# A change to a kernel

A Trainium2 kernel in raw Bass. Each change is traced through the code before it is run; then its result is given, and at the end why.

## The inputs

From the reference program:

~~~python
D_MODEL = 1024
BATCH = 1
SEQ = 256
DEPTH = 2
GRID_W = 64
CTX_LEN = 256
N_MIXERS = 2
N_HYENA = (DEPTH + N_MIXERS - 1) // N_MIXERS
N_MLSTM = DEPTH // N_MIXERS
N_SUB = 3
N_MOD = 3 * N_SUB
D_FF = 2816
NORM_EPS = 1e-6
POS_BASE = 10000.0
HY_ORDER = 2
HY_SHORT = 3
HY_EMB = 33
HY_BANDS = (HY_EMB - 1) // 2
HY_FILT_HIDDEN = 64
HY_DECAY_SLOW = -math.log(1e-2) / 1.5
HY_DECAY_FAST = -math.log(1e-2) / 0.3
ML_INNER = 2 * D_MODEL
ML_HEADS = 4
ML_HEAD_DIM = ML_INNER // ML_HEADS
ML_QKV_BLOCK = 4
ML_CONV = 3
ML_CHUNK = 64
ML_NORM_EPS = 1e-5
ML_FGATE_BIAS_LO = 3.0
ML_FGATE_BIAS_HI = 6.0
kernel_name = 'hyena_mlstm_macaron_dit'
~~~

The reference program's inputs, by name, type and shape:

~~~text
x: float32 [1, 256, 1024]
c: float32 [1, 1024]
ctx: float32 [1, 256, 1024]
c_ctx: float32 [1024]
ada_w: float32 [2, 1024, 9216]
ada_b: float32 [2, 9216]
norm_g: float32 [2, 3, 1024]
final_g: float32 [1024]
ffn_w_in: float32 [2, 2, 1024, 5632]
ffn_w_out: float32 [2, 2, 2816, 1024]
hy_w_in: float32 [1, 1024, 3072]
hy_b_in: float32 [1, 3072]
hy_conv_w: float32 [1, 3, 3072]
hy_conv_b: float32 [1, 3072]
hy_f_w1: float32 [1, 33, 64]
hy_f_b1: float32 [1, 64]
hy_f_w2: float32 [1, 64, 64]
hy_f_b2: float32 [1, 64]
hy_f_w3: float32 [1, 64, 4096]
hy_f_b3: float32 [1, 4096]
hy_f_freq: float32 [1, 2, 64]
hy_log_decay: float32 [1, 2, 2, 1024]
hy_skip: float32 [1, 2, 1024]
hy_w_out: float32 [1, 1024, 1024]
hy_b_out: float32 [1, 1024]
ml_w_up: float32 [1, 1024, 4096]
ml_conv_w: float32 [1, 3, 2048]
ml_conv_b: float32 [1, 2048]
ml_w_q: float32 [1, 512, 4, 4]
ml_w_k: float32 [1, 512, 4, 4]
ml_w_v: float32 [1, 512, 4, 4]
ml_w_gate: float32 [1, 6144, 16]
ml_b_gate: float32 [1, 16]
ml_norm_g: float32 [1, 2048]
ml_skip: float32 [1, 2048]
ml_w_down: float32 [1, 2048, 1024]
~~~

## The kernel

This version passes the check below. Parts that the changes do not touch are left out, as marked.

~~~python
import math
from contextlib import ExitStack
import numpy as np
import concourse.bass as bass
from concourse import mybir
F32 = mybir.dt.float32
F32R = mybir.dt.float32r
ALU = mybir.AluOpType
ACT = mybir.ActivationFunctionType
P = 128
D = 1024
KT = D // P
CTX = 256
LAT = 256
TOK = CTX + LAT
# ... lines 16 to 21 left out
INNER = 2 * D
HEADS = 4
DH = INNER // HEADS
HT = DH // P
IT = INNER // P
FILT = 64
# ... lines 28 to 34 left out
G_HYIN, G_HYOUT, G_MLUP, G_MLDN = 33, 45, 115, 131
# ... lines 36 to 46 left out
def build(nc, dram):
    at, n_vec = column_places()
    with ExitStack() as ctx:
# ... lines 50 to 57 left out
        def sem(name):
            return ctx.enter_context(nc.semaphore(name))
# ... lines 60 to 78 left out
        ident = fixed("ident", [P, P])
# ... lines 80 to 85 left out
        def col(name, i=0, n=1):
            return vec[:, at[name] + i:at[name] + i + n]
# ... lines 88 to 120 left out
        xs = over("xs", [P, IT, LAT], scr_at + 16384)
# ... lines 122 to 125 left out
        zs = over("zs", [P, IT, LAT], scr_at + 32768)
        row_i = over("row_i", [P, 2, TOK], tmp_at)
        row_f = over("row_f", [P, 2, TOK], tmp_at + 4096)
        row_c = over("row_c", [P, 2, TOK], ada_at)
# ... lines 130 to 136 left out
        ht = [over(f"ht{j}", [P, INNER], act_at + 8192 + 16384 * j) for j in range(2)]
        pt = over("pt", [P, 2, 4, P], act_at + 16384)
        pc = over("pc", [P, TOK], act_at + 20480)
        acols = over("acols", [P, 256], act_at + 22528)
        ym = over("ym", [P, IT, LAT], scr_at)
        out_sb = over("out_sb", [P, KT, LAT], scr_at)
        ps = ctx.enter_context(nc.psum_tensor("ps", [P, 8, 512], F32))
        s_const, s_tok, s_pos = sem("const_loaded"), sem("tokens_loaded"), sem("pos_loaded")
        s_mlp, s_w3, s_decay, s_fdft = sem("mlp_loaded"), sem("w3_loaded"), sem("decay_loaded"), sem("filter_dft_loaded")
        s_dft, s_bdt, s_mask, s_out = sem("dft_loaded"), sem("gate_w_loaded"), sem("mask_loaded"), sem("out_stored")
        w_loaded = [sem("w_loaded0"), sem("w_loaded1")]
        w_hi_done, w_lo_done, w_used = sem("w_hi_done"), sem("w_lo_done"), sem("w_used")
        ada_loaded = [sem("ada_loaded0"), sem("ada_loaded1")]
        ada_used, ada_evac, ada_cols, ada_mods = sem("ada_used"), sem("ada_evac"), sem("ada_cols"), sem("ada_mods")
        cond_zero, cond_ready = sem("cond_zero"), sem("cond_ready")
        h_ready, sq_ready, ss_done, std_ready = sem("h_ready"), sem("sq_ready"), sem("ss_done"), sem("std_ready")
        rstd_ready, diag_ready, rb_ready = sem("rstd_ready"), sem("diag_ready"), sem("rb_ready")
        tn_ready, uhi_ready, u_ready = sem("tn_ready"), sem("uhi_ready"), sem("u_ready")
        sq_added, in_free = sem("sq_added"), sem("in_free")
        coef_ready, silu_done, mul_done = sem("coef_ready"), sem("silu_done"), sem("mul_done")
        in_hi, in_lo, y_done = sem("in_hi"), sem("in_lo"), sem("y_done")
        f_pe, f_act, f_dve = sem("filter_pe"), sem("filter_act"), sem("filter_dve")
        pad_zero, pad_ready, conv_step = sem("pad_zero"), sem("pad_ready"), sem("conv_step")
        t_done, t_evac, fwd_done, fwd_evac = sem("t_done"), sem("t_evac"), sem("fwd_done"), sem("fwd_evac")
        pw_done, inv_done, z_done, hy_step = sem("pw_done"), sem("inv_done"), sem("z_done"), sem("hy_step")
        comb_step = sem("comb_step")
        masked = sem("masked")
        bd_loaded = [sem("bd_loaded0"), sem("bd_loaded1")]
        xm_ready, xc_step, xc_ready, xs_done = sem("xm_ready"), sem("xc_step"), sem("xc_ready"), sem("xs_done")
        kq_done, kq_evac, v_done, v_evac, qkv_done = (
            sem("kq_done"), sem("kq_evac"), sem("v_done"), sem("v_evac"), sem("qkv_done"))
        sc_done, sc_evac, z_evac = sem("sc_done"), sem("sc_evac"), sem("z_evac")
        sel_done, row_act, row_dve = sem("sel_done"), sem("row_act"), sem("row_dve")
        rcol_done, rcol_ready, bc_done, a_dve, a_exp = (
# ... lines 171 to 184 stand in the diff
        ACT_F = {s: i + 1 for i, s in enumerate(
            ["sin0", "sin1", "decay0", "window0"]
            + [f"{s}{u + (s in ('decay', 'window'))}" for u in range(4)
               for s in ("squares", "decay", "window", "re", "im", "sums") if u < 3 or s not in ("decay", "window")]
            + ["std"])}
        DVE_F = {s: i + 1 for i, s in enumerate(
            ["ones_row"] + [f"arg{g}_{k}" for g in range(2) for k in range(7)]
            + [f"{s}{u}" for u in range(4) for s in ("taps", "sum", "diff", "half", "all")] + ["rstd"])}
        A_STEPS = 9
        R = slice(0, HEADS)
        block = ctx.enter_context(nc.Block())
        @block.sync
        def _(sp):
# ... lines 198 to 203 left out
            def load_pairs(g, n):
                with sp.Fori(0, n) as i:
# ... lines 206 to 213 left out
            sp.dma_start(ident[:], dram["ident"]).then_inc(s_const, 16)
# ... lines 215 to 248 left out
            sp.wait_ge(out_ready, KT)
# ... lines 250 to 252 left out
        def _(pool):
# ... lines 254 to 262 left out
            pool.wait_ge(row_dve, ROW["g"])
            for it in range(8):
                hd, jt = it // 2, it % 2
                pool.wait_ge(sc_evac, hd + 1)
                pool.tensor_tensor(score_b[:, hd, jt], score[:, hd, jt, LATC], mask[:, 1, jt], ALU.mult).then_inc(masked, 1)
                pool.wait_ge(masked, 2 * it + 1)
                pool.tensor_tensor(score[:, hd, jt, LATC], score[:, hd, jt, LATC], mask[:, 0, jt],
                                   ALU.mult).then_inc(masked, 1)
        @block.scalar
        def _(act):
            def split_w(g, i=0):
                if g >= N_BLOCKS:
                    return
                act.wait_ge(w_loaded[g % 2], 16 * (g // 2 + 1) + 16 * i)
                if g >= 2:
                    act.wait_ge(w_used, g - 1 + 2 * i)
                act.activation(w_hi[:, g % 2, :], w_raw[:, g % 2, :], ACT.Copy).then_inc(w_hi_done, 1)
            def squares(n, cols):
                act.activation(col("warm"), col("one"), ACT.Sqrt)
                for m in range(KT):
# ... lines 283 to 288 left out
                act.activation(cols4[:, 0, 0:w], ps[:, 0, 0:w], ACT.Sqrt, bias=col("eps_norm")).then_inc(std_ready, 1)
            def affine(n, cols):
                act.wait_ge(ada_mods, ADA_PAIRS * n + 2)
                for k in range(KT):
                    act.wait_ge(tn_ready, 8 * n + k + 1)
                    for c, cd in SEQS:
                        if c.start >= cols.start:
                            last = act.activation(act_hi[:, k, c], tn[:, k % 4, c], ACT.Identity,
                                                  bias=mods[:, 24 * n + k, cd:cd + 1])
                    last.then_inc(uhi_ready, 1)
            def ffn_in(f, cols, first_out):
                g0 = G_FFN[f]
                def step(p, i=0):
# ... lines 302 to 305 left out
                    split_w(g0 + 2 * p + 2, i)
                    if p == NFI - 1:
                        first_out()
                    split_w(g0 + 2 * p + 3, i)
                step(0)
                with act.Fori(0, NFI - 2) as i:
                    step(1, i)
                step(NFI - 1)
            def out_proj(o, cols, src, first_ready):
                g0, nb = OUT_BLOCKS[o], OUT_N[o]
                def split_in(b, i=0):
                    if b < 2:
# ... lines 318 to 323 stand in the diff
                    split_w(g0 + b + 2, i)
                    if b + 2 < nb:
                        split_in(b + 2, i)
                def first():
# ... lines 328 to 334 stand in the diff
                            step(1, i)
                    for b in range(2 * loops, nb - 1):
                        step(b)
                return first, rest
            act.wait_ge(s_mlp, 32)
            act.wait_ge(cond_zero, 1)
            act.activation(cond_pad[:, :, 0:2], col("cond", 0, 16).rearrange("p (k c) -> p k c", c=2),
# ... lines 342 to 345 left out
            def windows(u):
# ... lines 347 to 349 left out
                act.activation(e, e, ACT.Exp).then_inc(f_act, 1)
# ... lines 351 to 353 left out
                for dr in range(2):
                    for t in range(2):
                        last = act.activation(window[:, dr, t], e[:, dr], ACT.Exp, scale=col("neg_t", t))
# ... lines 357 to 376 left out
            act.activation(rnorm[:], rnorm[:], ACT.Sqrt, bias=col("eps_filt")).then_inc(f_act, 1)
# ... lines 378 to 389 left out
            def hy_in(j, i=0):
                for t in range(2):
# ... lines 392 to 398 left out
                    act.activation(pad[:, t, :, 1:257],
                                   ps[:, 2 * (j % 2) + t, :].rearrange("p (s n) -> p s n", s=2), ACT.Identity,
                                   bias=vec[:, bass.ds(at["hy_b_in"] + tile + 4 * i, 1)]).then_inc(pad_ready, 1)
# ... lines 402 to 422 left out
            split_w(G_FFN[1] + 1)
            ffn(1, 2, ALLC)
            affine(3, ALLC)
            split_w(G_FFN[2] + 1)
            ffn(2, 3, ALLC)
            affine(4, ALLC)
            split_w(G_MLUP + 1)
            for j in range(8):
                for t in range(2):
# ... lines 432 to 434 left out
                    if t == 0:
                        act.wait_ge(w_used, G_MLUP + j + 1)
# ... lines 437 to 441 left out
                split_w(G_MLUP + j + 2)
# ... lines 443 to 445 left out
                for t in range(2):
                    tile = 2 * j + t
                    act.wait_ge(kq_done, tile + 1)
                    act.activation(q_head[:, tile % HT, :], ps[:, 5, 0:LAT], ACT.Copy)
                    act.activation(k_head[:, tile % HT, :], ps[:, 4, :], ACT.Copy).then_inc(kq_evac, 1)
# ... lines 451 to 472 stand in the diff
                z_step(3, i)
            act.wait_ge(row_dve, ROW["m"])
            act.activation(row_c[R], row_d[R], ACT.Exp, scale=-1.0).then_inc(row_act, 1)
            act.wait_ge(rcol_done, 1)
            act.activation(acols[:, 0:16], ps[:, 6, 0:16], ACT.Copy, scale=-1.0)
            act.activation(acols[:, 16:32], ps[:, 6, 16:32], ACT.Copy).then_inc(rcol_ready, 1)
            act.wait_ge(rcol_ready, 1)
            def weights(it):
                hd, jt = it // 2, it % 2
# ... lines 482 to 484 left out
                for dr in range(2):
                    c = (dr * 2 + jt) * HEADS + hd
                    act.activation(pd[it % 2][:, dr, :], ps[:, 4 - 2 * (hd % 2) + dr, :], ACT.Exp,
                                   bias=acols[:, c:c + 1]).then_inc(a_exp, 1)
            def values(it):
# ... lines 490 to 495 stand in the diff
                    values(it - 2)
                if it < 7:
                    weights(it + 1)
                act.wait_ge(pt_done, it + 1)
                if it >= 2:
# ... lines 501 to 513 stand in the diff
            affine(5, LATC)
            split_w(G_FFN[3] + 1)
            ffn(3, 5, LATC)
        @block.vector
        def _(dve):
            def split_w(g, i=0):
                if g >= N_BLOCKS:
                    return
                dve.wait_ge(w_hi_done, g + 1 + 2 * i)
                dve.tensor_tensor(w_lo[:, g % 2, :], w_raw[:, g % 2, :], w_hi[:, g % 2, :].bitcast(F32),
                                  ALU.subtract).then_inc(w_lo_done, 1)
# ... lines 525 to 529 left out
            def ada_bias(q):
                dve.wait_ge(ada_cols, q + 1)
                b = vec[:, bass.ds(at["ada_b"] + 4 * q, 4)].rearrange("p (a b) -> p a b", b=1)
                dve.tensor_tensor(mods[:, bass.ds(4 * q, 4), :], ps[:, 5, 0:8].rearrange("p (a b) -> p a b", b=2),
                                  b.to_broadcast([P, 4, 2]), ALU.add).then_inc(ada_mods, 1)
            def coefs(n):
                dve.wait_ge(ada_mods, ADA_PAIRS * (n + 1))
                g = col("norm_g", 8 * n, 8).rearrange("p (a b) -> p a b", b=1).to_broadcast([P, KT, 2])
                dve.scalar_tensor_tensor(coef_a[:, n], mods[:, 24 * n + 8:24 * n + 16, :], 1.0, g,
                                         ALU.add, ALU.mult).then_inc(coef_ready, 1)
                dve.tensor_scalar(coef_g[:, n], mods[:, 24 * n + 16:24 * n + 24, :], 1.0 if n % 3 == 1 else 0.5,
                                  None, ALU.mult).then_inc(coef_ready, 1)
            def norm(n, cols, final=False, pair=None):
                w = (cols.stop - cols.start) // P
                if n > 0:
                    split_w(NORM_BLOCKS[n])
                dve.wait_ge(std_ready, n + 1)
                dve.reciprocal(cols4[:, 1, 0:w], cols4[:, 0, 0:w]).then_inc(rstd_ready, 1)
                dve.wait_ge(rstd_ready, n + 1)
                for t in range(w):
                    last = dve.tensor_scalar(diag[:, t, :], ident[:], cols4[:, 1, t:t + 1], None, ALU.mult)
# ... lines 551 to 562 left out
                for k in range(KT):
                    if final:
                        dve.scalar_tensor_tensor(out_sb[:, k, :], h[:, k, cols], col("final_g", k), ps[:, 6, cols],
                                                 ALU.mult, ALU.mult).then_inc(out_ready, 1)
# ... lines 567 to 581 left out
            def add_squares(n, m, cols):
# ... lines 583 to 585 left out
                dve.tensor_tensor(sq_sum[:, cols], sq[:, 0, cols] if m == 1 else sq_sum[:, cols],
                                  sq[:, m % 2, cols], ALU.add).then_inc(sq_added, 1)
            def ffn_in(f, cols, first_out, q0=0, n_ada=0):
                g0 = G_FFN[f]
                def step(p, i=0, ada=False):
# ... lines 591 to 597 left out
                    dve.tensor_tensor(hidden[:, bass.ds(2 * p + 2 * i, 2), cols], silu_g[:, :, cols],
                                      ps[:, 2:4, cols], ALU.mult).then_inc(mul_done, 1)
                    split_w(g0 + 2 * p + 3, i)
# ... lines 601 to 603 left out
                if n_ada > 1:
                    with dve.Fori(0, n_ada - 1) as i:
                        step(1, i, True)
                first = max(n_ada, 1)
                if first < NFI - 1:
                    with dve.Fori(0, NFI - 1 - first) as i:
                        step(first, i)
                step(NFI - 1)
            def out_proj(o, cols):
                g0, nb = OUT_BLOCKS[o], OUT_N[o]
                def split_in(b, src, i=0):
                    dve.wait_ge(in_hi, IN_BEFORE[o] + b + 1 + 2 * i)
                    s = 2 * (b % 2)
                    dve.tensor_tensor(act_lo[:, s:s + 2, cols], src(b, i), act_hi[:, s:s + 2, cols].bitcast(F32),
                                      ALU.subtract).then_inc(in_lo, 1)
                if o == 1:
                    src = lambda b, i: hyp[:, 2 * b:2 * b + 2, :]
                elif o == 4:
                    src = lambda b, i: ym[:, bass.ds(2 * b + 4 * i, 2), :]
                else:
                    src = lambda b, i: hidden[:, bass.ds(2 * b + 4 * i, 2), cols]
                def step(b, i=0):
                    split_w(g0 + b + 2, i)
                    if b + 2 < nb:
                        split_in(b + 2, src, i)
                def first():
                    split_in(0, src)
                    split_in(1, src)
# ... lines 632 to 638 stand in the diff
                            step(1, i)
                    for b in range(2 * loops, nb - 2):
                        step(b)
                    dve.wait_ge(coef_ready, 2 * o + 2)
                    for m in range(KT):
                        dve.wait_ge(y_done, 8 * o + m + 1)
                        for c, cd in SEQS:
                            if c.start >= cols.start:
                                last = dve.scalar_tensor_tensor(h[:, m, c], ps[:, m, c], coef_g[:, o, m, cd:cd + 1],
                                                                h[:, m, c], ALU.mult, ALU.add)
# ... lines 649 to 651 left out
                    add_squares(o + 1, KT - 1, cols)
# ... lines 653 to 667 left out
            for stage in range(2):
                n = DVE_F[f"arg{stage}_0"] - 1
                dve.wait_ge(f_pe, PE_F[f"mlp{stage}"])
                bias = col("f_b1" if stage == 0 else "f_b2")[0:FILT]
                dve.tensor_scalar(X, ps[0:FILT, 2, 0:256], bias, col("f_freq", stage)[0:FILT],
                                  ALU.add, ALU.mult).then_inc(f_dve, 1)
                dve.wait_ge(f_dve, n + 1)
                dve.tensor_scalar(N, X, 1.0 / two_pi, magic, ALU.mult, ALU.add).then_inc(f_dve, 1)
                dve.wait_ge(f_dve, n + 2)
                dve.tensor_scalar(N, N, magic, None, ALU.subtract).then_inc(f_dve, 1)
                dve.wait_ge(f_dve, n + 3)
                dve.scalar_tensor_tensor(X, N, -c1, X, ALU.mult, ALU.add).then_inc(f_dve, 1)
                dve.wait_ge(f_dve, n + 4)
                dve.scalar_tensor_tensor(X, N, -c2, X, ALU.mult, ALU.add).then_inc(f_dve, 1)
                dve.wait_ge(f_dve, n + 5)
                dve.scalar_tensor_tensor(X, N, -c3, X, ALU.mult, ALU.add).then_inc(f_dve, 1)
# ... lines 684 to 688 left out
            for u in range(4):
# ... lines 690 to 701 left out
                dve.tensor_tensor(fsd[:, 0], fk[:, 0], fk[:, 1], ALU.add).then_inc(f_dve, 1)
                dve.tensor_tensor(fsd[:, 1], fk[:, 0], fk[:, 1], ALU.subtract).then_inc(f_dve, 1)
# ... lines 704 to 707 left out
                dve.tensor_tensor(fsq[:, 0], fsq[:, 0], fsq[:, 1], ALU.add).then_inc(f_dve, 1)
                dve.wait_ge(f_dve, DVE_F[f"half{u}"])
                dve.tensor_tensor(fsq[:, 0, 0], fsq[:, 0, 0], fsq[:, 0, 1], ALU.add).then_inc(f_dve, 1)
# ... lines 711 to 716 left out
                if u < 2:
                    for m in range(4 * u, 4 * u + 4):
                        dve.tensor_tensor(h[:, m, LATC], h[:, m, LATC], pos[:, m, :], ALU.add).then_inc(h_ready, 1)
# ... lines 720 to 724 left out
            dve.reciprocal(rnorm[:], rnorm[:]).then_inc(f_dve, 1)
# ... lines 726 to 731 left out
            def conv(dst, t, w0, wn, b0, tile, i, per, step_sem):
# ... lines 733 to 735 left out
                dve.tensor_scalar(dst, pad[:, t, :, 1:257], c(w0 + wn), c(b0), ALU.mult, ALU.add).then_inc(step_sem, 1)
                dve.wait_ge(step_sem, n + 1)
                dve.scalar_tensor_tensor(dst, pad[:, t, :, 0:256], c(w0), dst, ALU.mult, ALU.add).then_inc(step_sem, 1)
                dve.wait_ge(step_sem, n + 2)
                dve.scalar_tensor_tensor(dst, pad[:, t, :, 2:258], c(w0 + 2 * wn), dst,
                                         ALU.mult, ALU.add).then_inc(step_sem, 1)
# ... lines 742 to 766 left out
            def pointwise(st):
# ... lines 768 to 783 left out
                dve.tensor_tensor(zi, zi, pwb[:], ALU.add).then_inc(pw_done, 1)
            def gate(st):
# ... lines 786 to 802 left out
                dve.tensor_tensor(v, gate_t[:], x, ALU.mult).then_inc(z_done, 1)
# ... lines 804 to 812 left out
            split_w(G_FFN[1] + 1)
            ffn(1, 2, ALLC, q0=20, n_ada=10)
            norm(3, ALLC, pair=30)
            split_w(G_FFN[2] + 1)
            dve.wait_ge(s_bdt, 64)
            for kind in range(3):
                w = w4[:, kind].rearrange("p t (j a) -> p t j a", a=1).to_broadcast([P, IT, 4, 16])
                ins = dve.tensor_tensor(wg4[:, kind], wg4[:, kind], w, ALU.mult)
            ins.then_inc(comb_step, 1)
            dve.wait_ge(comb_step, 1)
            for kind in range(3):
                ins = dve.tensor_tensor(wg4[:, kind, :, 0:2], wg4[:, kind, :, 0:2], wg4[:, kind, :, 2:4], ALU.add)
            ins.then_inc(comb_step, 1)
            dve.wait_ge(comb_step, 2)
            for kind in range(3):
                ins = dve.tensor_tensor(wg4[:, kind, :, 0], wg4[:, kind, :, 0], wg4[:, kind, :, 1], ALU.add)
            ins.then_inc(comb_step, 1)
            dve.wait_ge(comb_step, 3)
            dve.tensor_tensor(w_comb[:, :, 0], wg4[:, 0, :, 0], wg4[:, 1, :, 0], ALU.add)
# ... lines 832 to 834 left out
            split_w(G_MLUP + 1)
            dve.memset(pad[:], 0.0).then_inc(pad_zero, 1)
            for j in range(8):
# ... lines 838 to 844 left out
                    conv(dst, t, at["ml_conv_w"], 16, at["ml_conv_b"], tile, 0, 0, xc_step)
                split_w(G_MLUP + j + 2)
                for t in range(2):
                    tile = 2 * j + t
                    dve.wait_ge(xc_ready, tile + 1)
# ... lines 850 to 868 stand in the diff
                for dr in range(2):
                    for part, c in enumerate((slice(0, CTX), slice(CTX, TOK))):
                        def view(x):
                            return x[:, ::-1] if dr else x
                        if part == 0:
                            init = 0.0
                        else:
                            init = out[R, dr, CTX - 1:CTX] if dr == 0 else out[R, dr, 0:1]
                            dve.wait_ge(row_dve, ROW[steps_of[2 * dr]])
                        s = view(src[R, dr, c])
                        dve.tensor_tensor_scan(view(out[R, dr, c]), s, zeros if second is None else s, init,
                                               op, op).then_inc(row_dve, 1)
# ... lines 881 to 892 stand in the diff
            def stats(it):
                dve.wait_ge(pv_evac, it + 1)
                hv = ht[it % 2][:, it // 2 * DH:(it // 2 + 1) * DH]
# ... lines 896 to 901 stand in the diff
                qn = acols[:, 32 + 2 * it:34 + 2 * it]
                qn_b = acols[:, 168 + it:169 + it]
                rd = acols[:, 48 + 2 * it:50 + 2 * it]
                p = pd[it % 2]
                dve.wait_ge(masked, 2 * it + 2)
                dve.wait_ge(a_exp, 2 * it + 1)
                dve.scalar_tensor_tensor(p[:, 0, :], p[:, 0, :], 1.0, score[:, hd, jt, :], ALU.min, ALU.mult,
                                         accum_out=qn[:, 0:1]).then_inc(a_dve, 1)
                dve.wait_ge(a_exp, 2 * it + 2)
                dve.scalar_tensor_tensor(p[:, 1, 0:CTX], p[:, 1, 0:CTX], 1.0, score[:, hd, jt, 0:CTX], ALU.min, ALU.mult,
                                         accum_out=qn[:, 1:2]).then_inc(a_dve, 1)
                dve.scalar_tensor_tensor(p[:, 1, LATC], p[:, 1, LATC], 1.0, score_b[:, hd, jt], ALU.min, ALU.mult,
                                         accum_out=qn_b).then_inc(a_dve, 1)
                dve.wait_ge(a_dve, n + 3)
                dve.tensor_tensor(qn[:, 1:2], qn[:, 1:2], qn_b, ALU.add).then_inc(a_dve, 1)
                dve.wait_ge(a_dve, n + 4)
                dve.scalar_tensor_tensor(rd, qn, -1.0, qn, ALU.mult, ALU.max).then_inc(a_dve, 1)
                dve.wait_ge(a_dve, n + 5)
                dve.tensor_tensor(rd, rd, rc[:, 1, :, jt, hd], ALU.max).then_inc(a_dve, 1)
                dve.wait_ge(a_dve, n + 6)
                dve.reciprocal(rd, rd).then_inc(a_dve, 1)
                dve.wait_ge(a_dve, n + 7)
                if it > 0:
                    dve.wait_ge(pt_done, it)
# ... lines 926 to 950 stand in the diff
            norm(5, LATC)
            split_w(G_FFN[3] + 1)
            ffn(3, 5, LATC)
            norm(6, LATC, final=True)
        @block.tensor
        def _(pe):
# ... lines 957 to 961 left out
            def in_block(g, i, bank, cols, norm_n=None, frees=False):
# ... lines 963 to 966 left out
                for k in range(KT):
                    if norm_n is not None:
                        pe.wait_ge(u_ready, 8 * norm_n + k + 1)
                    for t in range(2):
                        c = slice(t * P, t * P + P)
                        mm = product(ps[:, bank + t, cols], (wh[:, k, c], wl[:, k, c]),
                                     (act_hi[:, k, cols], act_lo[:, k, cols]), k == 0, k == KT - 1)
# ... lines 974 to 997 left out
            def square_sums(n, cols, block_done=False):
                pe.wait_ge(sq_added, 7 * n + KT - 1)
# ... lines 1000 to 1019 left out
            def ffn_in(f, n, cols, q0=0, n_ada=0, turned=None):
                g0 = G_FFN[f]
                def step(p, i=0, ada=False):
# ... lines 1023 to 1025 left out
                    if p == 0 and turned is not None:
# ... lines 1027 to 1035 left out
                if n_ada > 1:
                    with pe.Fori(0, n_ada - 1) as i:
                        step(1, i, True)
                first = max(n_ada, 1)
                if first < NFI - 1:
                    with pe.Fori(0, NFI - 1 - first) as i:
                        step(first, i)
                step(NFI - 1)
            def out_proj(o, cols, pairs, pair=None):
                g0, nb = OUT_BLOCKS[o], OUT_N[o]
# ... lines 1046 to 1051 left out
                    wl = w_lo[:, sw, :].rearrange("p (k c) -> p k c", c=D)
                    return lambda k, m: ((wh[:, k, m * P:m * P + P], wl[:, k, m * P:m * P + P]),
                                         (act_hi[:, 2 * s + k, cols], act_lo[:, 2 * s + k, cols]))
                def step(b, i=0):
                    pe.wait_ge(w_lo_done, g0 + b + 1 + 2 * i)
# ... lines 1057 to 1070 stand in the diff
                        step(2, i)
                for b in range(1 + 2 * loops, nb - 1):
                    step(b)
                b = nb - 1
                pe.wait_ge(w_lo_done, g0 + b + 1)
                pe.wait_ge(in_lo, IN_BEFORE[o] + b + 1)
                ops = operands(b)
                for m in range(KT):
# ... lines 1079 to 1202 left out
            def qkv(j):
                for t in range(2):
# ... lines 1205 to 1223 left out
                    pe.matmul(ps[0:16, 7, :], w_comb[:, tile, 0, :], xc[:, t, :], start=tile == 0, stop=tile == IT - 1,
                              skip_group_check=True)
                    pe.matmul(ps[32:48, 7, :], w_comb[:, tile, 1, :], pad[:, t, :, 1:257], start=tile == 0,
                              stop=tile == IT - 1, skip_group_check=True).then_inc(qkv_done, 1)
            up(0)
            for j in range(8):
                up(j + 1)
                qkv(j)
                if j % 2:
                    hd = j // 2
                    pe.wait_ge(kq_evac, HT * (hd + 1))
                    for jt in range(2):
                        for k in range(HT):
                            mm = pe.matmul(ps[:, 4 + jt, :], q_head[:, k, jt * P:jt * P + P], k_head[:, k, :],
                                           start=k == 0, stop=k == HT - 1)
                    mm.then_inc(sc_done, 1)
            up(9)
            pe.wait_ge(row_dve, ROW["gsum1"])
            pe.wait_ge(sc_evac, HEADS)
            pe.wait_ge(v_evac, IT)
            for g in range(2):
                if g == 1:
                    pe.wait_ge(sel_done, 1)
                for r in range(4):
                    a = slice(32 * g, 32 * g + 16)
                    mm = pe.matmul(ps[R, 4 + r, :], ident[a, 32 * g + 4 * r:32 * g + 4 * r + 4], gsum[a, :],
                                   start=g == 0, stop=g == 1)
                mm.then_inc(sel_done, 1)
            def z_block(j, i):
                pe.wait_ge(z_evac, j - 1 + 2 * i)
                in_block(G_MLUP + 8 + j, i, 2 * (j % 2), LATC)
# ... lines 1255 to 1261 stand in the diff
                        o0 = ((q * 2 + dr) * 2 + jt) * HEADS
                        mm = pe.transpose(ps[:, 6, o0:o0 + HEADS], rows[R, dr, CTX + jt * P:CTX + jt * P + P],
                                          ident[R, 0:HEADS])
            mm.then_inc(rcol_done, 1)
            pe.wait_ge(z_evac, 8)
            def spread(hd):
                if hd >= 2:
                    pe.wait_ge(a_exp, 4 * (hd - 1))
                for dr in range(2):
                    mm = pe.matmul(ps[:, 4 - 2 * (hd % 2) + dr, :], ident[R, hd:hd + 1].to_broadcast([HEADS, P]),
                                   row_g[R, dr, :], start=True, stop=True)
                mm.then_inc(bc_done, 1)
            def turn_p(it):
                pe.wait_ge(a_dve, A_STEPS * (it + 1))
                if it >= 2:
                    pe.wait_ge(pt_evac, it - 1)
                elif it == 0:
                    pe.wait_ge(rcol_ready, 1)
# ... lines 1280 to 1285 stand in the diff
            for it in range(8):
                hd = it // 2
                if it < 7:
# ... lines 1289 to 1294 stand in the diff
                for q in range(4):
# ... lines 1296 to 1308 stand in the diff
def constants():
    f = np.float32
    n = CTX
    t = np.arange(n, dtype=f)
    t_norm = (t / f(n - 1)).astype(f)
# ... lines 1314 to 1329 left out
    return {"t_norm": t_norm, "feats": feats, "dft_f": fwd.astype(f), "dft_i": inv.astype(f),
            "pos": emb.astype(f).T.reshape(KT, P, LAT).transpose(1, 0, 2), "mask": mask}
def lay_out(x, c, ctx, c_ctx, ada_w, ada_b, norm_g, final_g, ffn_w_in, ffn_w_out, hy_w_in, hy_b_in, hy_conv_w,
            hy_conv_b, hy_f_w1, hy_f_b1, hy_f_w2, hy_f_b2, hy_f_w3, hy_f_b3, hy_f_freq, hy_log_decay, hy_skip,
            hy_w_out, hy_b_out, ml_w_up, ml_conv_w, ml_conv_b, ml_w_q, ml_w_k, ml_w_v, ml_w_gate, ml_b_gate,
            ml_norm_g, ml_skip, ml_w_down):
# ... lines 1336 to 1338 left out
    def in_blocks(w):
        return w.reshape(KT, P, -1, 256).transpose(2, 1, 0, 3).reshape(-1, P, BLK)
    def out_blocks(w):
        return w.reshape(-1, 2, P, D).transpose(0, 2, 1, 3).reshape(-1, P, BLK)
    def ffn_blocks(layer, half):
        w = in_blocks(ffn_w_in[layer, half])
        pairs = np.stack([w[:NFI], w[NFI:]], axis=1).reshape(2 * NFI, P, BLK)
        return [pairs, out_blocks(ffn_w_out[layer, half])]
# ... lines 1347 to 1423 left out
~~~

## The check

Each version is built for the chip and then run in the instruction-level simulator with its race detector on. The run must end, and the outputs must be finite and agree with the reference within bounds. A version can fail by a data race, a semaphore race, a deadlock, NaN or inf, wrong values, a read of memory that it has not written, or a refusal by the build. The simulator fills memory that was never written with NaN and refuses most reads of bytes that still belong to an earlier tile.

## Change 1, to the kernel above

~~~diff
--- before.py
+++ after.py
@@ -171,14 +171,15 @@
             sem("rcol_done"), sem("rcol_ready"), sem("bc_done"), sem("a_dve"), sem("a_exp"))
         pt_done, pt_evac, pv_done, pv_evac, stat_done = (
             sem("pt_done"), sem("pt_evac"), sem("pv_done"), sem("pv_evac"), sem("stat_done"))
-        hn_std, hn_ready, hnt_done, ym_step = sem("hn_std"), sem("hn_ready"), sem("hnt_done"), sem("ym_step")
+        hn_std, hn_ready, hnt_done, ym_step, ym_ready = (
+            sem("hn_std"), sem("hn_ready"), sem("hnt_done"), sem("ym_step"), sem("ym_ready"))
         out_ready = sem("out_ready")
         IN_BEFORE = [0, 11, 15, 26, 37, 45]
         OUT_BLOCKS = [G_FFN[0] + 22, G_HYOUT, G_FFN[1] + 22, G_FFN[2] + 22, G_MLDN, G_FFN[3] + 22]
         OUT_N = [NFO, 4, NFO, NFO, 8, NFO]
         NORM_BLOCKS = [0] + [g + n for g, n in zip(OUT_BLOCKS, OUT_N)]
         ROW = {s: i + 1 for i, s in enumerate(
-            ("zero", "gsum0", "gsum1", "i0", "f0", "i1", "f1", "lf", "cum0", "cum1", "cum2", "cum3", "g",
+            ("zero", "gsum0", "gsum1", "i0", "f0", "i1", "f1", "abs", "lf", "cum0", "cum1", "cum2", "cum3", "g",
              "max0", "max1", "max2", "max3", "m"))}
         PE_F = {s: i + 1 for i, s in enumerate(
             ["mlp0", "mlp1"] + [f"{s}{u}" for u in range(4) for s in ("taps", "re", "im", "sums")])}
@@ -318,6 +319,8 @@
                         first_ready(act, b)
                     else:
                         act.wait_ge(w_used, g0 + b - 1 + 2 * i)
+                        if o == 4:
+                            act.wait_ge(ym_ready, b // 2 + 1)
                     s = 2 * (b % 2)
                     act.activation(act_hi[:, s:s + 2, cols], src(b, i), ACT.Copy).then_inc(in_hi, 1)
                 def step(b, i=0):
@@ -328,7 +331,7 @@
                     split_in(0)
                     split_in(1)
                 def rest():
-                    loops = (nb - 3) // 2
+                    loops = 0 if o == 4 else (nb - 3) // 2
                     if loops:
                         with act.Fori(0, loops) as i:
                             step(0, i)
@@ -451,22 +454,23 @@
                     act.wait_ge(v_done, tile + 1)
                     act.activation(v_tok[:, :, tile * P:tile * P + P],
                                    ps[:, 6, :].rearrange("p (a c) -> p a c", a=4), ACT.Copy).then_inc(v_evac, 1)
+                if j == 7:
+                    split_w(G_MLUP + 10)
                 if j % 2:
                     act.wait_ge(sc_done, j // 2 + 1)
                     act.activation(score[:, j // 2], ps[:, 4:6, :], ACT.Copy, scale=DH ** -0.5).then_inc(sc_evac, 1)
             act.wait_ge(xs_done, IT)
-            def z_step(j, i=0):
+            def z_step(j, i=0, split=True):
                 act.wait_ge(w_used, G_MLUP + 9 + j + 2 * i)
                 act.activation(zs[:, bass.ds(2 * j + 4 * i, 2), :], ps[:, 2 * (j % 2):2 * (j % 2) + 2, LATC],
                                ACT.Silu).then_inc(z_evac, 1)
-                split_w(G_MLUP + 10 + j, i)
-            z_step(0)
+                if split:
+                    split_w(G_MLUP + 10 + j, i)
+            z_step(0, split=False)
             z_step(1)
-            act.wait_ge(row_dve, ROW["f1"])
-            act.activation(row_c[R], row_f[R], ACT.Abs).then_inc(row_act, 1)
+            act.wait_ge(row_dve, ROW["abs"])
+            act.activation(row_c[R], row_c[R], ACT.Exp, scale=-1.0).then_inc(row_act, 1)
             act.wait_ge(row_act, 1)
-            act.activation(row_c[R], row_c[R], ACT.Exp, scale=-1.0).then_inc(row_act, 1)
-            act.wait_ge(row_act, 2)
             act.activation(row_c[R], row_c[R], ACT.Ln, bias=col("one")[R]).then_inc(row_act, 1)
             with act.Fori(0, 3) as i:
                 z_step(2, i)
@@ -490,6 +494,11 @@
                 act.wait_ge(pv_done, it + 1)
                 act.activation(ht[it % 2][:, it // 2 * DH:(it // 2 + 1) * DH], ps[:, 7 - 7 * (it % 2), :],
                                ACT.Copy).then_inc(pv_evac, 1)
+            def deviation(g):
+                act.wait_ge(stat_done, 8 * (g + 1))
+                act.activation(acols[:, 152 + 4 * g:156 + 4 * g],
+                               acols[:, 64 + 8 * g:72 + 8 * g].rearrange("p (a b) -> p a b", b=2)[:, :, 1],
+                               ACT.Sqrt, bias=col("eps_ml")).then_inc(hn_std, 1)
             weights(0)
             for it in range(8):
                 if it >= 2:
@@ -501,13 +510,13 @@
                     act.wait_ge(pv_done, it - 1)
                 act.activation(pt[:, it % 2], ps[:, 6 - 5 * (it % 2), :].rearrange("p (a c) -> p a c", a=4),
                                ACT.Copy).then_inc(pt_evac, 1)
+                if it == 6:
+                    deviation(0)
             values(6)
             values(7)
-            act.wait_ge(stat_done, 16)
-            act.activation(acols[:, 152:160], acols[:, 64:80].rearrange("p (a b) -> p a b", b=2)[:, :, 1],
-                           ACT.Sqrt, bias=col("eps_ml")).then_inc(hn_std, 1)
+            deviation(1)
             first, rest = out_proj(4, LATC, lambda b, i: ym[:, bass.ds(2 * b + 4 * i, 2), :],
-                                   lambda e, b: e.wait_ge(ym_step, 2 * IT))
+                                   lambda e, b: e.wait_ge(ym_ready, 1))
             first()
             rest()
             squares(5, LATC)
@@ -632,7 +641,7 @@
                 def rest():
                     if o < 5:
                         coefs(o + 1)
-                    loops = (nb - 3) // 2
+                    loops = 0 if o == 4 else (nb - 3) // 2
                     if loops:
                         with dve.Fori(0, loops) as i:
                             step(0, i)
@@ -850,19 +859,21 @@
                     dve.tensor_scalar(xs[:, tile, :], xc[:, t, LATC], col("ml_skip", tile), None,
                                       ALU.mult).then_inc(xs_done, 1)
             split_w(G_MLUP + 10)
-            split_w(G_MLUP + 11)
             dve.wait_ge(qkv_done, IT)
             dve.memset(cond_pad[:], 0.0).then_inc(row_dve, 1)
             zeros = cond_pad[R].rearrange("p k c -> p (k c)")
             for g in range(2):
                 dve.tensor_copy(gsum[32 * g:32 * g + 16, :], ps[32 * g:32 * g + 16, 7, :]).then_inc(row_dve, 1)
+            split_w(G_MLUP + 11)
             dve.wait_ge(sel_done, 2)
             for dr in range(2):
                 dve.tensor_scalar(row_i[R, dr], ps[R, 4 + 2 * dr, :], col("b_gate", 2 * dr)[R], None,
                                   ALU.add).then_inc(row_dve, 1)
                 dve.tensor_scalar(row_f[R, dr], ps[R, 5 + 2 * dr, :], col("b_gate", 2 * dr + 1)[R], None,
                                   ALU.add).then_inc(row_dve, 1)
-            dve.wait_ge(row_act, 3)
+            dve.wait_ge(row_dve, ROW["f1"])
+            dve.scalar_tensor_tensor(row_c[R], row_f[R], -1.0, row_f[R], ALU.mult, ALU.max).then_inc(row_dve, 1)
+            dve.wait_ge(row_act, 2)
             dve.scalar_tensor_tensor(row_f[R], row_f[R], 0.0, row_c[R], ALU.min, ALU.subtract).then_inc(row_dve, 1)
             def scans(out, src, second, op, steps_of):
                 dve.wait_ge(row_dve, ROW[steps_of[0]] - 1)
@@ -881,12 +892,14 @@
             scans(row_d, row_f, None, ALU.add, ("cum0", "cum1", "cum2", "cum3"))
             dve.wait_ge(row_dve, ROW["cum3"])
             dve.tensor_tensor(row_g[R], row_i[R], row_d[R], ALU.subtract).then_inc(row_dve, 1)
+            split_w(G_MLUP + 12)
             scans(row_e, row_g, True, ALU.max, ("max0", "max1", "max2", "max3"))
             dve.wait_ge(row_dve, ROW["max3"])
             dve.tensor_tensor(row_d[R], row_d[R], row_e[R], ALU.add).then_inc(row_dve, 1)
-            with dve.Fori(0, 3) as i:
-                split_w(G_MLUP + 12, i)
-                split_w(G_MLUP + 13, i)
+            split_w(G_MLUP + 13)
+            with dve.Fori(0, 2) as i:
+                split_w(G_MLUP + 14, i)
+                split_w(G_MLUP + 15, i)
             dve.wait_ge(rcol_ready, 1)
             dve.wait_ge(sc_evac, HEADS)
             rc = acols[:, 0:32].rearrange("p (q d j e) -> p q d j e", q=2, d=2, j=2)
@@ -896,6 +909,24 @@
                 dve.bn_stats(acols[:, 104 + 6 * it:110 + 6 * it], hv).then_inc(stat_done, 1)
                 dve.wait_ge(stat_done, 2 * it + 1)
                 dve.bn_aggr(acols[:, 64 + 2 * it:66 + 2 * it], acols[:, 104 + 6 * it:110 + 6 * it]).then_inc(stat_done, 1)
+            def normalize(g):
+                dve.wait_ge(hn_std, g + 1)
+                dve.reciprocal(acols[:, 160 + 4 * g:164 + 4 * g], acols[:, 152 + 4 * g:156 + 4 * g]).then_inc(hn_ready, 1)
+                dve.wait_ge(hn_ready, 5 * g + 1)
+                for it in range(4 * g, 4 * g + 4):
+                    hv = ht[it % 2][:, it // 2 * DH:(it // 2 + 1) * DH]
+                    dve.tensor_scalar(hv, hv, acols[:, 64 + 2 * it:65 + 2 * it], acols[:, 160 + it:161 + it],
+                                      ALU.subtract, ALU.mult).then_inc(hn_ready, 1)
+            def gate_heads(g):
+                dve.wait_ge(z_evac, 8)
+                for half in range(2):
+                    c0 = 8 * g + 4 * half
+                    for ct in range(c0, c0 + 4):
+                        dve.wait_ge(hnt_done, (ct | 1) + 1)
+                        dve.scalar_tensor_tensor(ym[:, ct, :], ps[:, 2 + ct // 2 % 4, ct % 2 * 256:ct % 2 * 256 + 256],
+                                                 col("ml_norm_g", ct), xs[:, ct, :], ALU.mult, ALU.add).then_inc(ym_step, 1)
+                    dve.wait_ge(ym_step, c0 + 4)
+                    dve.tensor_tensor(ym[:, c0:c0 + 4], ym[:, c0:c0 + 4], zs[:, c0:c0 + 4], ALU.mult).then_inc(ym_ready, 1)
             for it in range(8):
                 hd, jt = it // 2, it % 2
                 n = A_STEPS * it
@@ -926,25 +957,15 @@
                 dve.tensor_scalar(pc[:], p[:, 0, :], rd[:, 0:1], None, ALU.mult).then_inc(a_dve, 1)
                 dve.wait_ge(a_dve, n + 8)
                 dve.scalar_tensor_tensor(pc[:], p[:, 1, :], rd[:, 1:2], pc[:], ALU.mult, ALU.add).then_inc(a_dve, 1)
+                if it == 7:
+                    normalize(0)
                 if it >= 2:
                     stats(it - 2)
             stats(6)
+            gate_heads(0)
             stats(7)
-            dve.wait_ge(hn_std, 1)
-            dve.reciprocal(acols[:, 160:168], acols[:, 152:160]).then_inc(hn_ready, 1)
-            dve.wait_ge(hn_ready, 1)
-            dve.wait_ge(pv_evac, 8)
-            for it in range(8):
-                hv = ht[it % 2][:, it // 2 * DH:(it // 2 + 1) * DH]
-                dve.tensor_scalar(hv, hv, acols[:, 64 + 2 * it:65 + 2 * it], acols[:, 160 + it:161 + it],
-                                  ALU.subtract, ALU.mult).then_inc(hn_ready, 1)
-            dve.wait_ge(z_evac, 8)
-            for ct in range(IT):
-                dve.wait_ge(hnt_done, ct + 1)
-                dve.scalar_tensor_tensor(ym[:, ct, :], ps[:, 6 + ct % 2, 0:256], col("ml_norm_g", ct), xs[:, ct, :],
-                                         ALU.mult, ALU.add).then_inc(ym_step, 1)
-                dve.wait_ge(ym_step, 2 * ct + 1)
-                dve.tensor_tensor(ym[:, ct, :], ym[:, ct, :], zs[:, ct, :], ALU.mult).then_inc(ym_step, 1)
+            normalize(1)
+            gate_heads(1)
             first, rest = out_proj(4, LATC)
             first()
             rest()
@@ -1057,14 +1078,17 @@
                     pe.wait_ge(in_lo, IN_BEFORE[o] + b + 1 + 2 * i)
                     ops = operands(b)
                     for k in range(2):
-                        for m in ((4, 5, 6, 7, 0, 1, 2, 3) if f is not None else range(KT)):
+                        for m in ((6, 7, 0, 1, 2, 3, 4, 5) if o == 4 else
+                                  (4, 5, 6, 7, 0, 1, 2, 3) if f is not None else range(KT)):
+                            if o == 4 and b == 0 and k == 0 and m >= 2:
+                                pe.wait_ge(pv_evac, 8) if m > 5 else pe.wait_ge(ym_step, min(2 * m + 6, 16))
                             if f is not None and isinstance(b, int) and b == 0 and k == 0 and m == 0:
                                 pe.wait_ge(mul_done, NFI * (f + 1))
                             w, x = ops(k, m)
                             mm = product(ps[:, m, cols], w, x, b == 0 and k == 0, False)
                     mm.then_inc(w_used, 1)
                 step(0)
-                loops = (nb - 3) // 2
+                loops = 0 if o == 4 else (nb - 3) // 2
                 if loops:
                     with pe.Fori(0, loops) as i:
                         step(1, i)
@@ -1255,7 +1279,7 @@
             with pe.Fori(0, 3) as i:
                 z_block(2, i)
                 z_block(3, i)
-            pe.wait_ge(row_act, 4)
+            pe.wait_ge(row_act, 3)
             for q, rows in enumerate((row_e, row_c)):
                 for dr in range(2):
                     for jt in range(2):
@@ -1280,6 +1304,16 @@
                 for q in range(4):
                     mm = pe.transpose(ps[:, 6 - 5 * (it % 2), q * P:q * P + P], pc[:, q * P:q * P + P], ident[:])
                 mm.then_inc(pt_done, 1)
+            def turn_h(g):
+                pe.wait_ge(a_exp, 16)
+                for ct in range(8 * g, 8 * g + 8):
+                    pe.wait_ge(hn_ready, 5 * g + 3 + 2 * (ct // HT % 2))
+                    if g == 1:
+                        pe.wait_ge(ym_step, 2 * (ct // 2) - 6)
+                    for jt in range(2):
+                        mm = pe.transpose(ps[:, 2 + ct // 2 % 4, ct % 2 * 256 + jt * P:ct % 2 * 256 + jt * P + P],
+                                          ht[jt][:, ct * P:ct * P + P], ident[:])
+                    mm.then_inc(hnt_done, 1)
             spread(0)
             spread(1)
             turn_p(0)
@@ -1289,6 +1323,8 @@
                     turn_p(it + 1)
                 if it % 2 and hd < 2:
                     spread(hd + 2)
+                if it == 7:
+                    turn_h(0)
                 pe.wait_ge(pt_evac, it + 1)
                 if it >= 2:
                     pe.wait_ge(pv_evac, it - 1)
@@ -1296,13 +1332,7 @@
                     mm = pe.matmul(ps[:, 7 - 7 * (it % 2), :], pt[:, it % 2, q, :], v_tok[:, q, hd * DH:(hd + 1) * DH],
                                    start=q == 0, stop=q == 3)
                 mm.then_inc(pv_done, 1)
-            for ct in range(IT):
-                pe.wait_ge(hn_ready, 3 + 2 * (ct // HT))
-                if ct >= 2:
-                    pe.wait_ge(ym_step, 2 * (ct - 2) + 1)
-                for jt in range(2):
-                    mm = pe.transpose(ps[:, 6 + ct % 2, jt * P:jt * P + P], ht[jt][:, ct * P:ct * P + P], ident[:])
-                mm.then_inc(hnt_done, 1)
+            turn_h(1)
             out_proj(4, LATC, 0)
             ffn_in(3, 5, LATC)
             out_proj(5, LATC, 0)
~~~

### Trace

1. The diff, hunk by hunk.
 - New semaphore `ym_ready`. `ROW` gains "abs" before "lf".
 - ACT `split_in` for o=4 waits `ym_ready`. ACT, DVE and PE set `loops` to 0 for o=4.
 - ACT: `split_w(G_MLUP + 10)` moves into j=7, and `z_step(0)` loses its split. ACT `Abs` goes, and `row_act` counts shrink by one.
 - ACT: `deviation(g)` at it=6 and after `values(7)`. `first_ready` waits `ym_ready` 1.
 - DVE: split 11 moves behind the gsum copies, abs is computed on DVE, and splits 12 to 17 are spread out.
 - DVE: `normalize(g)` and `gate_heads(g)` replace the serial tail. `ym_step` is now one per tile.
 - PE: out_proj 4 takes bank order 6,7,0..5 with waits, `row_act` becomes 3, and `turn_h(g)` writes banks 2 to 5.

2. Row counts. DVE increments `row_dve` for zero, gsum0, gsum1, i0, f0, i1, f1, abs=8, lf=9, cum0=10. `scans` waits `ROW["cum0"] - 1` = 9, which is lf. The abs instruction waits f1=7 before reading `row_f`. ACT waits 8, then Exp gives `row_act` 1 and Ln gives 2; DVE waits 2. The Exp after "m" gives 3, and PE waits 3. max(-f, f) is |f|, so the values hold. The DVE write to `row_c` stands where ACT's stood, after `sel_done` 2. Counts close.

3. Does the moved split 10 block ACT in j=7? It waits `w_used` >= G_MLUP+9, meaning block 8 consumed. PE runs `up(8)` before `qkv(7)`, and ACT has passed `v_done` of j=7 by then. Score evacuation follows, so `sc_evac` still arrives. The raw slot of block 10 is that of block 8, which DVE split at j=6.

4. Can split 11 form a cycle? DVE copies gsum first, which frees PE past `ROW["gsum1"]`. DVE then waits for ACT's split 11 in `z_step(1)`, which waits for block 9, used by `up(9)`; its low half was split in j=7. ACT is past `z_step(0)` with no need of DVE beyond `xs_done`. No cycle.

5. Splits 12 to 17. DVE split 12 after "g" waits for ACT `z_step(2, 0)`, which waits for block 10 used. PE `z_block(2, 0)` needs low half 10 (done) and `z_evac` 1 (done). ACT reaches it after Ln, and DVE has passed `row_act` 2 only after the same Ln. Split 13 comes after "m". The Fori of two trips gives 14, 15, then 16, 17, so every block from 12 to 17 is split once, in order. ACT waits "m" only after its loop, and "m" needs split 12 only. Closed.

6. Statistics. `stats(it)` adds two to `stat_done`. `deviation(0)` waits 8, stats 0 to 3, the last issued by DVE at it=5 after `pv_evac` 4, which ACT gives at its own it=5. It reads odd columns of 64..71, the variances, and writes 152..155; g=1 uses 72..79 and 156..159. bn_stats columns end at 151 and `qn_b` starts at 168, so nothing overlaps.

7. `normalize(0)` at DVE it=7: `hn_std` 1 comes from ACT it=6, which needs `pt_done` 7 and `stat_done` 8, both earlier. Reciprocal gives `hn_ready` 1, and four scalings give 5. The second group waits 6 and ends at 10. The removed `pv_evac` 8 wait is replaced by the one in `stats(7)`. The bn_aggr means read as scalars were ordered through `stat_done` and `hn_std`, so the stale read the Trainium skill's Vector engine page warns of is guarded.

8. `turn_h(0)` on PE it=7. ct 0..3 waits `hn_ready` 3 (its 0, 1); ct 4..7 waits 5. For g=1 the values are 8 and 10. All match. PE has already issued `turn_p(6)` and pv(6), so DVE can pass its `a_dve` steps and ACT can do `values(6)`. DVE `stats(5)` needs `pv_evac` 6 from pv(5). No cycle.

9. Banks 2 to 5: last content was `spread`, read by ACT. `a_exp` 16 is two times eight, so all reads have ended. ct 0,1 go to bank 2, ct 6,7 to bank 5. Does DVE read one half while PE writes the other? It waits `(ct | 1) + 1`, i.e. both halves. `turn_h(1)`: ct=8 waits `ym_step` 2, ct=10 waits 4, ct=14 waits 8; each covers both old tiles of its bank. Transposes overwrite and clear only bits, as the Trainium skill's PSUM page states, so the first half's data survives.

10. `gate_heads`. `ym_step` reaches c0+4 after each four tiles: 4, 8, 12, 16. The product then increments `ym_ready` to 1..4. It now writes `ym[0:8]`, at scr_at to +8192, possibly while pv(7) reads `v_tok` and `pt`. Could `v_tok` lie there? Its declaration is left out; it holds 4*2048*4 = 32 KiB, and starting at scr_at would cover live `xs` at +16384. `pt` is at act_at + 16384. Score and pd reads by DVE are over. `xs` and `zs` are separate, with `z_evac` 8 awaited.

11. `split_in` reads `ym` tiles 2b, 2b+1: b=0,1 under `ym_ready` 1, b=2,3 under 2, b=6,7 under 4. ACT writes `act_hi` planes 0..3, bytes 0..8191 if it starts at act_at with 2048-byte planes (its declaration is not printed), below `ht0` at 8192, which PE may still read in `turn_h(1)`. Because ACT is past `stat_done` 16, pv(7) has finished as well. DVE writes `act_lo` only after `gate_heads(1)`, when pt and pc have no reader.

12. out_proj 4 banks: 6 and 7 after `pv_evac` 8; 0 is covered by the same wait; 1 by `pt_evac` 8; banks 2..5 wait 10, 12, 14, 16, matching ct 8..15. The `in_lo` wait follows `gate_heads(1)` in any case. Unrolled trips: PE 0, 1..6, then 7; ACT 0..6; DVE 0..5. These equal the looped sequences.

13. No fault is found. The riskiest new access is `turn_h(1)` rewriting banks 2 to 5 under DVE's reads, closed by `pe.wait_ge(ym_step, 2 * (ct // 2) - 6)`. The unprinted overlays leave a small doubt. The forecast is a pass.

Verdict before the run: it passes the check (chance of passing: 88 in 100).

### Result

The version passed the check.

## Why change 1 passed

A near version failed with a data race:

~~~text
PsumBankConflict: PSUM bank conflict (core 0): DVE READ(ps) and the earlier PE WRITE(ps) both use PSUM bank 2, partitions 0-31, and nothing orders them: the earlier instruction is PE instruction #7315 and engine DVE is only synchronized with PE instructions through #7313.
Prior Instruction I-8193 :  PE Matmult out=[dt.float32@ps_set+1408:[[4096, 128], [1, 128]]] in=[dt.float32@ident_61_set:[[128, 128], [1, 128]], dt.float32@ht1_115_set+128:[[2048, 128], [1, 128]]] start_tensor_calc=True stop_tensor_calc=True is_transpose=True tile_size=(128, 128) tile_position=(0, 0)  update:S[hnt_done]++1
[cut]
~~~

From that version to this one:

~~~diff
--- before.py
+++ after.py
@@ -923,5 +923,5 @@
                     c0 = 8 * g + 4 * half
                     for ct in range(c0, c0 + 4):
-                        dve.wait_ge(hnt_done, ct + 1)
+                        dve.wait_ge(hnt_done, (ct | 1) + 1)
                         dve.scalar_tensor_tensor(ym[:, ct, :], ps[:, 2 + ct // 2 % 4, ct % 2 * 256:ct % 2 * 256 + 256],
                                                  col("ml_norm_g", ct), xs[:, ct, :], ALU.mult, ALU.add).then_inc(ym_step, 1)
~~~

The easiest place to break is the handover of banks 2 to 5 from PE to DVE. `turn_h` puts two head tiles in one bank: ct 0 in columns 0 to 255 of bank 2 and ct 1 in columns 256 to 511. PE may still be writing tile 1 when tile 0 is ready.

The near version waited `ct + 1`, so the read for ct 0 needed only `hnt_done` 1. Its message names the PE transpose at `ps_set+1408`. That is 2 * 512 + 384: bank 2, the second half of tile 1, with `ht1` columns from 128 as input. DVE was synchronized only through PE #7313, while this write is #7315. The byte ranges differ, but the bank is the same.

The rule stands in the message and in the Trainium skill's PSUM page: two engines must be ordered by bank and 32-partition quadrant, not by address. `dve.wait_ge(hnt_done, (ct | 1) + 1)` demands 2 for ct 0 and 1, so no write to the pair's bank is pending. In the other direction, `pe.wait_ge(ym_step, 2 * (ct // 2) - 6)` demands 2, 4, 6, 8 before banks 2, 3, 4, 5 are rewritten. Both old tiles of each bank have then been read.

The trace in hindsight. The forecast was right. Step 9 decided it: it asked whether DVE reads one half while PE writes the other, and closed that with `(ct | 1) + 1`. Its final ranking put the `ym_step` wait first; the near run shows the fault on the `hnt_done` side, which step 9 had also closed. Step 10 on the place of `v_tok` and step 11 on `act_hi` rested on left-out declarations. The pass settles that the checker found no conflict there, though the addresses remain unprinted. A run on a chip is not run.

To carry over. When a change packs two tiles into one PSUM bank, check that the reader waits for the last write to the bank, not just for its own tile, and that the writer's next pass waits for the reads of both tiles.
